# A change to a kernel

A Trainium2 kernel in raw Bass. Each change is traced through the code before it is run; then its result is given, and at the end why.

## The inputs

From the reference program:

~~~python
D_MODEL = 1024
BATCH = 1
SEQ = 128
DEPTH = 1
DEC_BATCH = 1
DEC_SEQ = 2048
PAST_LEN = 256
GRID_W = 64
NA_HEAD_DIM = 64
NA_WIDTH = D_MODEL // 2
NA_HEADS = NA_WIDTH // NA_HEAD_DIM
NA_KH_MAX = 8
NA_KW = 16
NA_QB = 16
NA_KC = min(GRID_W, NA_QB + NA_KW)
HG_DK = 64
HG_DV = 64
HG_WIDTH = D_MODEL // 4
HG_HEADS = HG_WIDTH // HG_DK
HG_CHUNK = 64
POOL_WINDOWS = (2, 4, 8, 16)
POOL_GROUPS = len(POOL_WINDOWS)
POOL_WIDTH = D_MODEL // 4
POOL_GROUP_DIM = POOL_WIDTH // POOL_GROUPS
MIX_WIDTH = NA_WIDTH + HG_WIDTH + POOL_WIDTH
IN_WIDTH = 3 * NA_WIDTH + 5 * HG_WIDTH + POOL_WIDTH
N_EXPERTS = 16
EXPERT_FF = 1024
EC_CAPACITY_FACTOR = 2
CTX_BLOCK = 128
EPS = 1e-6
NEG_BIG = -1e30
kernel_name = 'hybrid_na_hgrn2_pool_ec_diffusion_step'
_drawn_inputs = setup_inputs
def setup_inputs(seed: int = 0) -> dict:
    key = jax.random.key(seed)
    ks = jax.random.split(key, 24)
    D = D_MODEL
    def nrm(k, shape, s=1.0):
        return jax.random.normal(k, shape, jnp.float32) * s
    return {
        'x_prompt': nrm(ks[0], (BATCH, SEQ, D)),
        'x_sample': nrm(ks[1], (DEC_BATCH, DEC_SEQ, D)),
        'cache_na_k': nrm(ks[2], (DEC_BATCH, DEPTH, PAST_LEN, NA_HEADS, NA_HEAD_DIM)),
        'cache_na_v': nrm(ks[3], (DEC_BATCH, DEPTH, PAST_LEN, NA_HEADS, NA_HEAD_DIM)),
        'state_hgrn': nrm(ks[4], (DEC_BATCH, DEPTH, 2, HG_HEADS, HG_DK, HG_DV), 0.5),
        'c': nrm(ks[5], (DEC_BATCH, D)),
        'c_ctx': nrm(ks[6], (D,)),
        'ada_w': nrm(ks[7], (DEPTH, D, 6 * D), 0.5 * D ** -0.5),
        'ada_b': nrm(ks[8], (DEPTH, 6 * D), 0.02),
        'norm_pre_mix': 1.0 + nrm(ks[9], (DEPTH, D), 0.05),
        'norm_post_mix': 1.0 + nrm(ks[10], (DEPTH, D), 0.05),
        'norm_pre_ffn': 1.0 + nrm(ks[11], (DEPTH, D), 0.05),
        'norm_post_ffn': 1.0 + nrm(ks[12], (DEPTH, D), 0.05),
        'w_in': nrm(ks[13], (DEPTH, D, IN_WIDTH), D ** -0.5),
        'w_out': nrm(ks[14], (DEPTH, MIX_WIDTH, D), MIX_WIDTH ** -0.5),
        'na_rpb': nrm(ks[15], (DEPTH, NA_HEADS, 2 * NA_KH_MAX - 1, 2 * NA_KW - 1), 0.5),
        'hg_lb': nrm(ks[16], (DEPTH, 2, HG_WIDTH), 0.5),
        'hg_norm': 1.0 + nrm(ks[17], (DEPTH, HG_WIDTH), 0.05),
        'pool_w': nrm(ks[18], (DEPTH, POOL_GROUPS, POOL_GROUP_DIM, POOL_GROUP_DIM), POOL_GROUP_DIM ** -0.5),
        'pool_scale': 1.0 + nrm(ks[19], (DEPTH, POOL_WIDTH), 0.05),
        'w_router': nrm(ks[20], (DEPTH, D, N_EXPERTS), D ** -0.5),
        'w_gate': nrm(ks[21], (DEPTH, N_EXPERTS, D, EXPERT_FF), D ** -0.5),
        'w_up': nrm(ks[22], (DEPTH, N_EXPERTS, D, EXPERT_FF), D ** -0.5),
        'w_down': nrm(ks[23], (DEPTH, N_EXPERTS, EXPERT_FF, D), EXPERT_FF ** -0.5),
    }
def setup_inputs(seed=0):
    import zlib
    import numpy as np
    out = dict(_drawn_inputs(seed))
    spreads = {}
    factors = {'state_hgrn': 34.782, 'norm_post_ffn': 4.116, 'hg_norm': 2.873}
    for name, (base, spread) in spreads.items():
        noise = np.random.default_rng([zlib.crc32(name.encode()), seed]).standard_normal(out[name].shape)
        drawn = base * np.exp(spread * noise) if base else spread * noise
        out[name] = __import__('jax').numpy.asarray(drawn.astype(out[name].dtype))
    for name, factor in factors.items():
        out[name] = (out[name] * factor).astype(out[name].dtype)
    return out
~~~

## The kernel

This version passes the check below. Parts that the changes do not touch are left out, as marked.

~~~python
import numpy as np
import concourse.bass as bass
from concourse import mybir
from contextlib import ExitStack
F32 = mybir.dt.float32
F32R = mybir.dt.float32r
BF16 = mybir.dt.bfloat16
I32 = mybir.dt.int32
ALU = mybir.AluOpType
ACT = mybir.ActivationFunctionType
AX = mybir.AxisListType
P = 128
D = 1024
KD = D // P
N_LAT, N_CTX = 2048, 128
TILES = (N_LAT + N_CTX) // P
LAT_TILES = N_LAT // P
CTX_TILE = LAT_TILES
N_TOK = TILES * P
PAST = 256
HD = 64
NA_W, HG_W, POOL_W = 512, 256, 256
# ... lines 23 to 25 left out
E_N, FF = 16, 1024
CAP_LAT, CAP_CTX = 2 * N_LAT // E_N, 2 * N_CTX // E_N
NEG_BIG = -1e30
LAT, CTX = 0, 1
GRID_W, Q_COLS, K_COLS, SKEW_ROWS = 64, 16, 32, 23
# ... lines 31 to 45 left out
    def sb(self, name, shape, dt=F32):
        return self.stack.enter_context(self.nc.sbuf_tensor(name, shape, dt))
    def ps(self, name, shape=(P, 512), dt=F32):
        return self.stack.enter_context(self.nc.psum_tensor(name, list(shape), dt))
    def sem(self, name):
        self.sems.append(self.nc.alloc_semaphore(name))
        return self.sems[-1]
# ... lines 53 to 57 left out
            def _(pool):
                nc.gpsimd.memset(g.ident[:, :], 0.0).then_inc(s_fill, 1)
                nc.gpsimd.memset(g.ones[:, :], 1.0)
                nc.gpsimd.memset(g.eps[:, :], EPS)
                pool.wait_ge(s_fill, 1)
                nc.gpsimd.affine_select(out=g.ident[:, :], in_=g.ident[:, :], compare_op=ALU.not_equal, fill=1.0,
                                        base=0, pattern=[[-1, P]], channel_multiplier=1)
HG_MASKS = 12
POOL_MASKS = 24
MASKS = 2 * HG_MASKS + POOL_MASKS
# ... lines 68 to 70 left out
    sums, after, keep = hg_masks(masks, rev)
    def keep_if(ap, base, cm, pattern):
        link(nc.gpsimd.affine_select(out=ap, in_=ap, compare_op=ALU.is_ge, fill=0.0, base=base,
                                     pattern=pattern, channel_multiplier=cm))
# ... lines 75 to 84 left out
        S = P >> l
# ... lines 86 to 118 left out
    _, prev, nxt = pool_masks(masks)
    def keep_if(ap, base, cm, step):
        link(nc.gpsimd.affine_select(out=ap, in_=ap, compare_op=ALU.is_ge, fill=0.0, base=base,
                                     pattern=[[step, P]], channel_multiplier=cm))
# ... lines 123 to 136 left out
    cur, _, _ = pool_masks(masks)
# ... lines 138 to 144 left out
    link(nc.vector.scalar_tensor_tensor(out=cnt[:, 3, :], in0=cnt[:, 1, :], scalar=float(-w), in1=cnt[:, 2, :],
                                        op0=ALU.add, op1=ALU.add))
# ... lines 147 to 153 left out
def trunk_in(nc, g, a, out, gates, masks_d, q_d, k_d, v_d, hgp, pads, bias_q, bias_k, v_w):
# ... lines 155 to 161 left out
    LOADS, PLACES, H = 3, 3 * KD // 2, KD // 2
# ... lines 163 to 173 left out
        rest = held[:, MASKS * P:]
        band = rest[:, 0:4 * P].rearrange("p (n t) -> p n t", t=P)
        cnt = rest[:, 4 * P:8 * P].rearrange("p (n t) -> p n t", t=P)
# ... lines 177 to 198 left out
        ps = [m.ps(f"hp_ps{i}") for i in range(4)]
# ... lines 200 to 210 left out
        s_w = [m.sem(f"hp_w{i}") for i in range(LOADS)]
# ... lines 212 to 214 left out
        s_flip, s_low, s_ck, s_tab, s_vw = (m.sem("hp_" + x) for x in ("flip", "low", "ck", "tab", "vw"))
# ... lines 216 to 303 left out
        def high(k):
            return ex[:, k % 2, 0:columns(stores[k][0])].bitcast(F32R)
        def low(k):
            return res[:, k % 2, :, :].rearrange("p s c -> p (s c)")[:, 0:columns(stores[k][0])].bitcast(F32R)
# ... lines 308 to 417 left out
                def link(ins):
                    n[0] += 1
                    ins.then_inc(s_pc, 1)
                    pool.wait_ge(s_pc, n[0])
# ... lines 422 to 711 left out
                def link(ins):
                    k[0] += 1
                    ins.then_inc(s_dc, 1)
                    dve.wait_ge(s_dc, k[0])
# ... lines 716 to 817 left out
def hg_pass(nc, g, a, out, hgp, masks_d, rev, o_fwd):
    with Mem(nc) as m:
        hm = m.sb(f"hg_masks{rev}", [P, HG_MASKS, P])
        sums32, after32, keep = hg_masks(hm, rev)
        sums, after = m.sb(f"hg_sums{rev}", [P, 6, P], F32R), m.sb(f"hg_after{rev}", [P, P], F32R)
        order = [CTX_TILE] + (list(range(LAT_TILES))[::-1] if rev else list(range(LAT_TILES)))
        T, NS = len(order), 2 * len(order)
        R = 6
        NEAR, FAR = 2 * P, slice(2 * P, 3 * P)
        slot_lf = 3 if rev else 1
        rows = m.sb(f"hg_rows{rev}", [P, R, 5, HG_W])
# ... lines 829 to 839 left out
        S = [m.sb(f"hg_S{i}{rev}", [P, 2, P]) for i in range(2)]
# ... lines 841 to 845 left out
        pT, pX2, pO, pU = (m.ps(f"hg_p{x}{rev}") for x in ("T", "X2", "O", "U"))
        pA = m.ps(f"hg_pA{rev}", (P, 2, 512))
        pX1 = [m.ps(f"hg_pX1{i}{rev}") for i in range(2)]
        sem = lambda x: m.sem(f"hg_{x}_{rev}")
        s_in = [sem(f"in{i}") for i in range(R)]
        s_init, s_s0, s_masks, s_mr, s_zero = map(sem, ("init", "s0", "masks", "mr", "zero"))
        s_lh, s_ll, s_tr, s_qk, s_x1, s_x2, s_e2, s_exp = map(sem, ("lh", "ll", "tr", "qk", "x1", "x2", "e2", "exp"))
        s_w, s_k, s_a, s_am, s_as, s_o, s_u, s_st, s_oev = map(sem, ("w", "k", "a", "am", "as", "o", "u", "st", "oev"))
# ... lines 854 to 1156 left out
    first = KEY_ROWS * gk
# ... lines 1158 to 1162 left out
def attention(nc, g, a, out, bias_q, bias_k, q_d, k_d, v_d, v_w, sums_d):
    with Mem(nc) as m:
# ... lines 1165 to 1170 left out
        R = 8
        PT = m.sb("at_P", [P, R, 512])
        FQ = m.sb("at_bias_q", [P, 2, 2048])
# ... lines 1174 to 1184 left out
        MX = m.ps("at_MX", (P, 2, 512))
        SB = [m.ps(f"at_SB{i}") for i in range(3)]
        O = [m.ps(f"at_O{i}") for i in range(2)]
        PM = m.ps("at_PM")
        sem = lambda x: m.sem("at_" + x)
# ... lines 1190 to 1192 left out
        s_so = [sem(f"so{i}") for i in range(2)]
        s_log = sem("log")
        s_new, s_one, s_c, s_d, s_cap = map(sem, ("new", "one", "c", "d", "cap"))
# ... lines 1196 to 1247 left out
        def rows_of(h):
            return slice(HD * (h % 2), HD * (h % 2) + HD)
# ... lines 1250 to 1254 left out
        with nc.Block() as block:
# ... lines 1256 to 1342 left out
            def _(pool):
                n = [0]
                def link(ins):
                    n[0] += 1
                    ins.then_inc(s_c, 1)
                    pool.wait_ge(s_c, n[0])
# ... lines 1349 to 1352 left out
                nc.gpsimd.iota(fi[:, :], [[1, K_COLS]], base=0, channel_multiplier=0,
                               allow_small_or_imprecise_dtypes=True).then_inc(s_cap, 1)
# ... lines 1355 to 1408 left out
                def scale(u):
# ... lines 1410 to 1412 left out
                    if u % 5 < J_N:
                        grid = g.mixA[r, h // 2, 0:N_LAT].rearrange("p (r c) -> p r c", c=GRID_W)
                        dst = grid[:, :, Q_COLS * (u % 5):Q_COLS * (u % 5) + Q_COLS]
# ... lines 1416 to 1508 left out
            def _(act):
                def exps(z):
# ... lines 1511 to 1513 left out
                    if is_local(z):
                        act.wait_ge(s_bias, N_LOCAL[z + 1])
                        src = PT[:, z % R, 0:w]
                    else:
                        act.wait_ge(s_st, z + 1)
                        src = SB[z % 3][:, 0:w]
# ... lines 1520 to 1553 left out
            def _(dve):
                n = [0]
                def link(ins):
                    n[0] += 1
                    ins.then_inc(s_d, 1)
                    dve.wait_ge(s_d, n[0])
# ... lines 1560 to 1591 left out
                def block_max(u, i):
# ... lines 1593 to 1596 left out
                    if j == J_N:
                        src, dst, bias = MX[:, 0, 0:P], junk[:, 0, 0:P], FQ[:, 0, 384:384 + P]
                    else:
# ... lines 1600 to 1602 left out
                        src, dst = MX[:, :, 0:w], junk[:, :, 0:w]
# ... lines 1604 to 1627 left out
def mix_and_project(nc, g, a, gates, masks_d, hgp, x1_d, xn_d):
# ... lines 1629 to 1631 left out
    with Mem(nc) as m:
# ... lines 1633 to 1651 left out
        Y = [m.ps(f"op_Y{i}", (P, 2, 512)) for i in range(2)]
        T0, T1 = m.ps("op_T0"), m.ps("op_T1")
        pp, py = m.ps("po_pp", (P, 2, 256)), m.ps("po_py")
        sem = lambda x: m.sem("op_" + x)
        s_w, s_g, s_x, s_mh = sem("w"), sem("g"), [sem("x0"), sem("x1")], sem("mh")
        s_wo, s_wh, s_wl, s_mixh, s_ml = [sem("wo0"), sem("wo1")], sem("wh"), sem("wl"), sem("mix_high"), sem("mix_low")
        s_y, s_q1, s_r1, s_t1, s_x1, s_q2, s_r2, s_xn, s_c = map(sem, ("y", "q1", "r1", "t1", "x1d", "q2", "r2", "xn", "c"))
        s_T, s_ea, s_ed, s_lg, s_mx, s_ex, s_ri, s_af = map(sem, ("T", "ea", "ed", "lg", "mx", "ex", "ri", "af"))
# ... lines 1660 to 1667 left out
        with nc.Block() as block:
# ... lines 1669 to 1717 left out
            def _(pool):
                nc.gpsimd.memset(pw[:, :, :], 0.0).then_inc(s_wz, 1)
                nc.gpsimd.memset(mh[:, :], -0.5).then_inc(s_mh, 1)
                pool.wait_ge(s_mh, 1)
                k = 0
                for t in range(TILES):
                    for i, (done, ready) in enumerate(((s_q1, s_r1), (s_q2, s_r2))):
                        v = st[:, t % 2, i:i + 1]
                        pool.wait_ge(done, t + 1)
                        nc.gpsimd.tensor_scalar(v, v, 1.0 / D, EPS, ALU.mult, ALU.add).then_inc(s_c, 1)
                        k += 1
                        pool.wait_ge(s_c, k)
                        nc.gpsimd.tensor_tensor(v, v, mh[:, :], ALU.pow).then_inc(ready, 1)
            @block.tensor
            def _(pe):
                def means(t):
# ... lines 1734 to 1740 left out
                    for pr in range(2):
# ... lines 1742 to 1751 left out
                        for i, (rows, mat) in enumerate(terms):
                            last = nc.tensor.matmul(pp[:, pr, :].rearrange("p (w t) -> p w t", w=2), rows, mat, start=(i == 0), stop=(i == len(terms) - 1),
                                                    skip_group_check=True)
# ... lines 1755 to 1882 left out
            def _(dve):
# ... lines 1884 to 1951 left out
                for t in range(TILES + 1):
# ... lines 1953 to 1960 left out
                    if t < TILES:
                        normed(t)
                    if t + 5 < LAT_TILES:
# ... lines 1964 to 1973 stand in the diff
        spread, over = m.sb("ch_spread", [P, 3, P]), m.sb("ch_over", [P, 3 * P], BF16)
        same, alike = m.sb("ch_same", [P, E_N]), m.sb("ch_alike", [P, 2, 8, E_N], F32R)
        part, wide = m.sb("ch_part", [P, 2, 2], F32R), m.sb("ch_wide", [P, 2, P])
# ... lines 1977 to 2014 stand in the diff
                    nc.tensor.transpose(pt[:, i * P:(i + 1) * P], g.aff[:, 8 * i:8 * i + 8, :].rearrange("p t e -> p (t e)"), g.ident[:, :])
                nc.tensor.transpose(pt[0:E_N, 2 * P:3 * P], g.aff[:, CTX_TILE, :], g.ident[:, :]).then_inc(s_sp, 1)
                for r in range(BITS):
                    for i in range(2):
                        pe.wait_ge(s_m, 2 * r + i + 1)
                        last = nc.tensor.matmul(pc[:, 2 * i:2 * i + 2], alike[:, i].rearrange("p t e -> p (t e)"), part[:, i, :],
                                                start=True, stop=True, skip_group_check=True)
                    last.then_inc(s_cnt, 1)
                pe.wait_ge(s_wide, 1)
# ... lines 2024 to 2027 left out
                for t in range(LAT_TILES):
                    nc.tensor.matmul(pc[:, 0:E_N], one[:, :], mask[:, t, :], start=(t == 0), stop=(t == LAT_TILES - 1),
                                     skip_group_check=True)
                nc.tensor.matmul(pc[:, E_N:2 * E_N], one[:, :], mask[:, CTX_TILE, :], start=True,
                                 stop=True, skip_group_check=True).then_inc(s_cnt, 1)
                for r, x in enumerate((eq, chosen)):
                    pe.wait_ge(s_m, 2 * BITS + 2 + r)
                    nc.tensor.matmul(pp[:, 0:ALL], before[:, :], x[:, :, :].rearrange("p t e -> p (t e)"), start=True, stop=False,
                                     skip_group_check=True)
                    for d in range(1, LAT_TILES):
# ... lines 2038 to 2053 stand in the diff
                def link(ins):
                    k[0] += 1
# ... lines 2056 to 2063 stand in the diff
                    return x[:, 0:E_N].unsqueeze(1).to_broadcast([P, LAT_TILES, E_N])
                def count(i):
                    f, (n, c) = cand[:, :].bitcast(F32), ((P, slice(0, 2 * P)), (E_N, slice(2 * P, 3 * P)))[i]
                    v = spread[0:n].rearrange("p i t -> p (i t)")[:, c]
                    nc.vector.tensor_scalar(over[0:n, c], v, f[0:n, i:i + 1], 0.0, ALU.is_ge, ALU.add,
                                            accum_out=part[0:n, i, 0:1]).then_inc(s_m, 1)
# ... lines 2070 to 2089 left out
                compare(mask, thr, ALU.is_gt).then_inc(s_m, 1)
                compare(eq, thr, ALU.is_equal).then_inc(s_m, 1)
                dve.wait_ge(s_cnt, BITS + 1)
                nc.vector.tensor_scalar(need[:, 0:E_N], pc[:, 0:E_N], -1.0, float(CAP_LAT), ALU.mult, ALU.add)
                link(nc.vector.tensor_scalar(need[:, E_N:], pc[:, E_N:2 * E_N], -1.0, float(CAP_CTX), ALU.mult, ALU.add))
                dve.wait_ge(s_pre, 1)
                ppv = pp[:, 0:ALL].rearrange("p (t e) -> p t e", e=E_N)
                nc.vector.tensor_tensor(t0[:, 0:LAT_TILES, :], ppv[:, 0:LAT_TILES, :], per_expert(need), ALU.is_lt)
# ... lines 2098 to 2139 stand in the diff
    CHUNKS = 6
    CW = 2 * P
    LOADS, SPLITS = 3, 4
    AHEAD = SPLITS - 1
    UNITS = 2 * CHUNKS
    GROUPS = ((0, P), (P, P), (2 * P, CAP_CTX))
# ... lines 2146 to 2152 stand in the diff
        hs = m.sb("ex_hs", [P, 2, CAP])
# ... lines 2154 to 2223 stand in the diff
                    nc.gpsimd.tensor_copy(sel_out[0:CAP_CTX, 2:3], g.rows[0:CAP_CTX, 2:3, e]).then_inc(s_so, 1)
                    pool.wait_ge(s_so, e + 1)
                    for b in range(2):
                        pool.wait_ge(s_re[b], 3 * e + 3)
                    for i in range(3):
                        n = P if i < 2 else CAP_CTX
                        src = YR[:, i, :] if i < 2 else YC[:, :]
                        pool.indirect_dma_start(ff_d, bass.IndirectOffsetOnAxis(ap=sel_out[0:n, i:i + 1], axis=0), src, None,
                                                compute_op=ALU.add).then_inc(s_sc, 16)
                for e in range(E_N):
                    body(e, e == 0, e == E_N - 1)
                pool.wait_ge(s_sc, 48 * E_N)
# ... lines 2236 to 2240 left out
            def _(pe):
                def inputs(e, first, blocks=range(KD)):
                    pe.wait_ge(s_g, 48 * e + 48)
                    for k in blocks:
                        b = k % 2
                        if k >= 2:
                            pe.wait_ge(s_xe[b], (KD // 2) * e + k // 2)
                        elif not first:
# ... lines 2249 to 2255 stand in the diff
                    for b in range(2):
                        if i == 0:
                            pe.wait_ge(s_ye[b], (DB // 2) * e + DB // 2)
# ... lines 2259 to 2264 left out
                def body(e, first, last):
# ... lines 2266 to 2268 left out
                    for f in range(FB):
                        pe.wait_ge(s_low, UNITS * e + f + 1)
                        _, high, low = unit(f)
                        if f >= 2 or not first:
                            pe.wait_ge(s_h, FB * e + f - 1)
                        for i, ps in enumerate((G, U)):
                            for k in range(KD):
                                mm = product(ps[f % 2][:, 0:CAP], high[:, i, k, :], low[:, i, k, :], xsH[:, k, :], xsL[:, k, :],
                                             k == 0, k == KD - 1)
# ... lines 2278 to 2286 stand in the diff
                        _, high, low = unit(FB + d // 2)
                        c = slice((d % 2) * P, (d % 2 + 1) * P)
                        if d >= 2:
                            pe.wait_ge(s_ye[d % 2], (DB // 2) * e + d // 2)
# ... lines 2291 to 2296 stand in the diff
                        if not last and d < KD // 2 - 1:
                            inputs(e + 1, first, (2 * d + 2, 2 * d + 3))
                    if last:
                        for i in range(3):
                            outputs(e, i, KD // 2)
                over_experts(pe, body)
            def rows(e, i, b):
                n = P if i < 2 else CAP_CTX
                dst = YR[:, i, b * 512:(b + 1) * 512] if i < 2 else YC[:, b * 512:(b + 1) * 512]
                return dst, T[b][0:n, :], g.gatev[0:n, i, e:e + 1] if isinstance(e, int) else g.gatev[0:n, i, bass.ds(e, 1)]
            @block.scalar
            def _(act):
# ... lines 2309 to 2320 left out
                def outputs(e, i):
# ... lines 2322 to 2324 left out
                    dst, src, gate = rows(e, i, 0)
                    nc.scalar.activation(dst, src, ACT.Copy, scale=gate).then_inc(s_re[0], 1)
                def high(e, u, first, last):
                    if u >= UNITS:
                        if last:
                            return
                        e, u, first = e + 1, u - UNITS, False
                    q = u // 2
                    act.wait_ge(s_w[q % LOADS], 64 * e + 32 * (q // LOADS) + 32)
                    if u >= SPLITS:
                        act.wait_ge(s_gu, FB * e + u - SPLITS + 1)
                    elif not first:
                        act.wait_ge(s_dn, DB * e - DB + 2 * u + 2)
                    v, h, _ = unit(u)
# ... lines 2339 to 2346 stand in the diff
                        act.wait_ge(s_gu, FB * e + f + 1)
                        if f >= 2 or not first:
                            act.wait_ge(s_h, FB * e + f - 1)
                        nc.scalar.activation(sil[:, f % 2, :], G[f % 2][:, 0:CAP], ACT.Silu).then_inc(s_sil, 1)
# ... lines 2351 to 2367 left out
            def _(dve):
# ... lines 2369 to 2382 left out
                def outputs(e, i):
                    dve.wait_ge(s_ty, 6 * e + 2 * i + 2)
                    if i == 0 and not (isinstance(e, int) and e == 0):
                        dve.wait_ge(s_sc, 48 * e)
                    dst, src, gate = rows(e, i, 1)
                    nc.vector.tensor_scalar(dst, src, gate, None, ALU.mult).then_inc(s_re[1], 1)
                def low(e, u, last):
                    if u >= UNITS and last:
                        return
                    dve.wait_ge(s_high, UNITS * e + u + 1)
                    v, h, l = unit(u % UNITS)
# ... lines 2394 to 2401 stand in the diff
                        dve.wait_ge(s_sil, FB * e + f + 1)
                        if f == 0 and not first:
                            dve.wait_ge(s_dn, DB * e)
                        nc.vector.tensor_tensor(hs[:, f % 2, :], sil[:, f % 2, :], U[f % 2][:, 0:CAP], ALU.mult).then_inc(s_hv, 1)
                        dve.wait_ge(s_hv, FB * e + f + 1)
                        nc.vector.tensor_copy(hsH[:, f, :], hs[:, f % 2, :]).then_inc(s_hh, 1)
                        dve.wait_ge(s_hh, FB * e + f + 1)
# ... lines 2409 to 2414 stand in the diff
                        if d % 2 == 0:
                            low(e, FB + AHEAD + d // 2, last)
                        else:
# ... lines 2418 to 2420 left out
                            nc.vector.tensor_copy(yT[:, d, :], Y[1][:, 0:CAP]).then_inc(s_ye[1], 1)
# ... lines 2422 to 2427 left out
def finish(nc, g, gates, x1_d, ff_d, out):
    R = 4
    with Mem(nc) as m:
# ... lines 2431 to 2435 left out
        sem = lambda x: m.sem("fi_" + x)
        s_g, s_mh, s_q, s_c, s_r, s_t, s_y = map(sem, ("g", "mh", "q", "c", "r", "t", "y"))
# ... lines 2438 to 2442 left out
            def _(sp):
                sp.dma_start(G2[:, :, :], gates[1].partition_broadcast(P)).then_inc(s_g, 16)
                for t in range(TILES):
                    if t >= R:
                        sp.wait_ge(s_y, t - R + 1)
                    sp.dma_start(ff[:, t % R, :], ff_d[t * P:(t + 1) * P, :]).then_inc(s_in[t % R], 16)
                    sp.dma_start(x1[:, t % R, :], x1_d[t * P:(t + 1) * P, :]).then_inc(s_in[t % R], 16)
            @block.gpsimd
            def _(pool):
                nc.gpsimd.memset(mh[:, :], -0.5).then_inc(s_mh, 1)
                pool.wait_ge(s_mh, 1)
                for t in range(TILES):
                    v = st[:, t:t + 1]
                    pool.wait_ge(s_q, t + 1)
                    nc.gpsimd.tensor_scalar(v, v, 1.0 / D, EPS, ALU.mult, ALU.add).then_inc(s_c, 1)
                    pool.wait_ge(s_c, t + 1)
                    nc.gpsimd.tensor_tensor(v, v, mh[:, :], ALU.pow).then_inc(s_r, 1)
            @block.scalar
            def _(act):
                for t in range(TILES + 1):
                    if t < TILES:
                        act.wait_ge(s_in[t % R], 32 * (t // R + 1))
                        if t >= 1:
                            act.wait_ge(s_q, t)
                        nc.scalar.activation(sq[:, :], ff[:, t % R, :], ACT.Square, accum_out=st[:, t:t + 1]).then_inc(s_q, 1)
                    if t >= 1:
                        act.wait_ge(s_y, t)
                        act.dma_start(y_rows(t - 1), y[:, (t - 1) % R, :]).then_inc(s_o[(t - 1) % R], 16)
                for b in range(R):
                    act.wait_ge(s_o[b], 16 * ((TILES + R - 1 - b) // R))
            @block.vector
            def _(dve):
                dve.wait_ge(s_g, 16)
                for t in range(TILES):
                    b = t % R
                    dve.wait_ge(s_r, t + 1)
                    if t >= R:
                        dve.wait_ge(s_o[b], 16 * (t // R))
                    nc.vector.scalar_tensor_tensor(out=y[:, b, :], in0=ff[:, b, :], scalar=st[:, t:t + 1],
                                                   in1=G2[:, LAT if t < LAT_TILES else CTX, :], op0=ALU.mult, op1=ALU.mult).then_inc(s_t, 1)
                    dve.wait_ge(s_t, t + 1)
                    nc.vector.tensor_tensor(y[:, b, :], y[:, b, :], x1[:, b, :], ALU.add).then_inc(s_y, 1)
class Globals:
    pass
def program(nc, a, out):
    dram = lambda name, shape: nc.dram_tensor(name, shape, F32, kind="Internal").ap()
# ... lines 2489 to 2498 left out
    xn_d = dram("xn_rows", [N_TOK, D])
    ff_d = dram("ff_rows", [N_TOK, D])
    with Mem(nc) as m:
        g = Globals()
        g.ident = m.sb("ident", [P, P])
# ... lines 2504 to 2509 left out
        g.aff = m.sb("affinities", [P, TILES, E_N])
        g.rows = m.sb("chosen_rows", [P, 3, E_N], I32)
        g.gatev = m.sb("chosen_gates", [P, 3, E_N])
        with Mem(nc) as mm:
            g.mixA = mm.sb("mix_attention", [P, 4, N_TOK])
            attention(nc, g, a, out, bias_q, bias_k, q_d, k_d, v_d, v_w, sums_d)
            g.mixB = mm.sb("mix_rest", [P, 2, N_TOK])
            with Mem(nc) as mo:
                o_fwd = mo.sb("o_fwd", [P, TILES, HG_W])
# ... lines 2519 to 2525 stand in the diff
        'norm_pre_mix', 'norm_post_mix', 'norm_pre_ffn', 'norm_post_ffn', 'w_in', 'w_out', 'na_rpb',
        'hg_lb', 'hg_norm', 'pool_w', 'pool_scale', 'w_router', 'w_gate', 'w_up', 'w_down']
_OUTS = [('y_prompt', (1, N_CTX, D)), ('y_sample', (1, N_LAT, D)), ('nk', (1, 1, N_CTX, 8, HD)),
# ... lines 2529 to 2545 left out
~~~

## The check

Each version is built for the chip and then run in the instruction-level simulator with its race detector on. The run must end, and the outputs must be finite and agree with the reference within bounds. A version can fail by a data race, a semaphore race, a deadlock, NaN or inf, wrong values, a read of memory that it has not written, or a refusal by the build. The simulator fills memory that was never written with NaN and refuses most reads of bytes that still belong to an earlier tile.

## Change 1, to the kernel above

~~~diff
--- before.py
+++ after.py
@@ -1964,10 +1964,50 @@
                         row_low(t + 5)
                     if t >= 1:
                         soft(t - 1)
-def choose(nc, g, ff_d):
+class Lists:
+    pass
+def list_state(m):
+    L = Lists()
+    L.NP = 5
+    L.place, L.spot = m.sb("li_place", [P, TILES, E_N]), m.sb("li_spot", [P, TILES, E_N])
+    L.pay = m.sb("li_pay", [P, TILES, E_N, L.NP], BF16)
+    L.slot, L.OH = m.sb("li_slot", [P, P], BF16), m.sb("li_OH", [P, TILES, P], BF16)
+    L.halves, L.got = m.sb("li_halves", [P, TILES, 2, L.NP], BF16), m.sb("li_got", [P, 3, L.NP])
+    L.s_oh, L.s_l, L.s_got, L.s_le = (m.sem("li_" + x) for x in ("oh", "l", "got", "le"))
+    return L
+def of_expert(x, n):
+    return x[:, :, n:n + 1] if isinstance(n, int) else x[:, :, bass.ds(n, 1)]
+def list_marks(nc, dve, L, n):
+    if not (isinstance(n, int) and n == 0):
+        dve.wait_ge(L.s_l, n)
+    nc.vector.tensor_tensor(L.OH[:, :, :], L.slot[:, :].unsqueeze(1).to_broadcast([P, TILES, P]),
+                            of_expert(L.spot, n).to_broadcast([P, TILES, P]), ALU.is_equal)
+    pay = L.pay[:, :, n:n + 1, :] if isinstance(n, int) else L.pay[:, :, bass.ds(n, 1), :]
+    pay = pay.rearrange("p t e n -> p t (e n)")
+    for h, op in ((0, ALU.is_lt), (1, ALU.is_ge)):
+        last = nc.vector.scalar_tensor_tensor(out=L.halves[:, :, h, :], in0=of_expert(L.place, n).to_broadcast([P, TILES, L.NP]),
+                                              scalar=P + 0.5, in1=pay, op0=op, op1=ALU.mult)
+    last.then_inc(L.s_oh, 1)
+def list_products(nc, pe, L, pl, n):
+    pe.wait_ge(L.s_oh, n + 1)
+    if not (isinstance(n, int) and n == 0):
+        pe.wait_ge(L.s_got, n)
+    for t in range(LAT_TILES):
+        nc.tensor.matmul(pl[:, 0:2 * L.NP], L.OH[:, t, :], L.halves[:, t, :, :].rearrange("p h n -> p (h n)"),
+                         start=(t == 0), stop=(t == LAT_TILES - 1), skip_group_check=True)
+    nc.tensor.matmul(pl[:, 2 * L.NP:3 * L.NP], L.OH[:, CTX_TILE, :], L.halves[:, CTX_TILE, 0, :],
+                     start=True, stop=True, skip_group_check=True).then_inc(L.s_l, 1)
+def list_decode(nc, dve, g, L, pl, n):
+    dve.wait_ge(L.s_l, n + 1)
+    nc.vector.tensor_copy(L.got[:, :, :], pl[:, 0:3 * L.NP].rearrange("p (h n) -> p h n", n=L.NP)).then_inc(L.s_got, 1)
+    dve.wait_ge(L.s_got, n + 1)
+    nc.vector.scalar_tensor_tensor(out=of_expert(g.rows, n), in0=L.got[:, :, 1:2], scalar=float(P), in1=L.got[:, :, 0:1],
+                                   op0=ALU.mult, op1=ALU.add)
+    nc.vector.tensor_reduce(of_expert(g.gatev, n), L.got[:, :, 2:L.NP], AX.X, ALU.add).then_inc(L.s_le, 1)
+def choose(nc, g, ff_d, L, zero, s_clear, load, high, low, gather):
     LE, ALL = LAT_TILES * E_N, TILES * E_N
     BITS = 30
-    NP = 5
+    NP = L.NP
     with Mem(nc) as m:
         thr = m.sb("ch_thr", [P, 2 * E_N])
         cand, cut = m.sb("ch_cand", [P, 2], I32), m.sb("ch_cut", [P, 2], I32)
@@ -1977,38 +2017,40 @@
         one, before = m.sb("ch_one", [P, P], BF16), m.sb("ch_before", [P, P], BF16)
         mask, eq, chosen = (m.sb("ch_" + x, [P, TILES, E_N], BF16) for x in ("mask", "eq", "chosen"))
         need = m.sb("ch_need", [P, 2 * E_N])
-        t0, place = m.sb("ch_t0", [P, TILES, E_N]), m.sb("ch_place", [P, TILES, E_N])
-        slot = m.sb("ch_slot", [P, P], BF16)
-        OH = m.sb("ch_OH", [P, 2, TILES, P], BF16)
-        pay = m.sb("ch_pay", [P, TILES, E_N, NP], BF16)
-        halves = m.sb("ch_halves", [P, TILES, E_N, 2 * NP], BF16)
-        lists = m.sb("ch_lists", [P, 3, E_N, NP])
-        rowf = m.sb("ch_rowf", [P, 3, E_N])
-        pc, pp, pt = m.ps("ch_pc"), m.ps("ch_pp"), m.ps("ch_pt")
-        pl = [m.ps(f"ch_pl{i}") for i in range(2)]
+        t0, rest = m.sb("ch_t0", [P, TILES, E_N]), m.sb("ch_rest", [P, TILES, E_N])
+        pc, pp, pt, pl = m.ps("ch_pc"), m.ps("ch_pp"), m.ps("ch_pt"), m.ps("ch_pl")
         sem = lambda x: m.sem("ch_" + x)
-        s_k, s_cst, s_m, s_cnt, s_d, s_pre, s_oh, s_l, s_le = map(sem, ("k", "cst", "m", "cnt", "d", "pre", "oh", "l", "le"))
-        s_sp, s_wide, s_back = map(sem, ("sp", "wide", "back"))
-        zero = m.sb("ch_zero", [P, D])
-        s_z, s_zo = sem("z"), sem("zo")
+        s_k, s_cst, s_m, s_cnt, s_d, s_pre, s_sp, s_wide, s_back, s_pay, s_zo = map(
+            sem, ("k", "cst", "m", "cnt", "d", "pre", "sp", "wide", "back", "pay", "zo"))
         with nc.Block() as block:
             @block.sync
             def _(sp):
-                sp.wait_ge(s_z, 1)
+                load(sp)
+                sp.wait_ge(s_clear, 1)
                 sp.dma_start(ff_d.rearrange("(t p) d -> p t d", p=P), zero[:, :].unsqueeze(1).to_broadcast([P, TILES, D])).then_inc(s_zo, 16)
                 sp.wait_ge(s_zo, 16)
             @block.gpsimd
             def _(pool):
-                nc.gpsimd.memset(zero[:, :], 0.0).then_inc(s_z, 1)
+                nc.gpsimd.memset(zero[:, :], 0.0).then_inc(s_clear, 1)
                 nc.gpsimd.memset(one[:, :], 1.0)
                 nc.gpsimd.memset(before[:, :], 1.0).then_inc(s_k, 1)
-                nc.gpsimd.iota(slot[:, :], [[1, P]], base=0, channel_multiplier=0, allow_small_or_imprecise_dtypes=True)
-                nc.gpsimd.iota(pay[:, :, :, 0:1], [[0, ALL]], base=0, channel_multiplier=1, allow_small_or_imprecise_dtypes=True)
-                nc.gpsimd.iota(pay[:, :, :, 1:2], [[1, TILES], [0, E_N]], base=0, channel_multiplier=0,
+                nc.gpsimd.iota(L.slot[:, :], [[1, P]], base=1, channel_multiplier=0, allow_small_or_imprecise_dtypes=True)
+                nc.gpsimd.iota(L.pay[:, :, :, 0:1], [[0, ALL]], base=0, channel_multiplier=1, allow_small_or_imprecise_dtypes=True)
+                nc.gpsimd.iota(L.pay[:, :, :, 1:2], [[1, TILES], [0, E_N]], base=0, channel_multiplier=0,
                                allow_small_or_imprecise_dtypes=True).then_inc(s_k, 1)
                 pool.wait_ge(s_k, 2)
                 nc.gpsimd.affine_select(out=before[:, :], in_=before[:, :], compare_op=ALU.is_ge, fill=0.0, base=-1,
                                         pattern=[[1, P]], channel_multiplier=-1).then_inc(s_cst, 1)
+                nc.gpsimd.tensor_copy(L.pay[:, :, :, 2], g.aff[:, :, :]).then_inc(s_pay, 1)
+                pool.wait_ge(s_pay, 1)
+                nc.gpsimd.tensor_tensor(rest[:, :, :], g.aff[:, :, :], L.pay[:, :, :, 2], ALU.subtract).then_inc(s_pay, 1)
+                pool.wait_ge(s_pay, 2)
+                nc.gpsimd.tensor_copy(L.pay[:, :, :, 3], rest[:, :, :]).then_inc(s_pay, 1)
+                pool.wait_ge(s_pay, 3)
+                nc.gpsimd.tensor_tensor(L.pay[:, :, :, 4], rest[:, :, :], L.pay[:, :, :, 3], ALU.subtract).then_inc(s_pay, 1)
+                pool.wait_ge(L.s_le, 1)
+                pool.wait_ge(s_zo, 16)
+                gather(pool)
             @block.tensor
             def _(pe):
                 for i in range(2):
@@ -2038,16 +2080,12 @@
                         last = nc.tensor.matmul(pp[:, d * E_N:LE], one[:, :], x[:, 0:LAT_TILES - d, :].rearrange("p t e -> p (t e)"),
                                                 start=False, stop=(d == LAT_TILES - 1), skip_group_check=True)
                     last.then_inc(s_pre, 1)
-                for e in range(E_N):
-                    pe.wait_ge(s_oh, e + 1)
-                    if e >= 2:
-                        pe.wait_ge(s_le, e - 1)
-                    o = OH[:, e % 2]
-                    for t in range(LAT_TILES):
-                        nc.tensor.matmul(pl[e % 2][:, 0:2 * NP], o[:, t, :], halves[:, t, e, :],
-                                         start=(t == 0), stop=(t == LAT_TILES - 1), skip_group_check=True)
-                    nc.tensor.matmul(pl[e % 2][0:CAP_CTX, 2 * NP:3 * NP], o[:, CTX_TILE, 0:CAP_CTX], pay[:, CTX_TILE, e, :],
-                                     start=True, stop=True, skip_group_check=True).then_inc(s_l, 1)
+                for n in range(2):
+                    list_products(nc, pe, L, pl, n)
+            @block.scalar
+            def _(act):
+                for u in range(3):
+                    high(act, u)
             @block.vector
             def _(dve):
                 k = [0]
@@ -2056,8 +2094,7 @@
                     ins.then_inc(s_d, 1)
                     dve.wait_ge(s_d, k[0])
                 aff_l, aff_c = g.aff[:, 0:LAT_TILES, :], g.aff[:, CTX_TILE, :]
-                def compare(dst, thresholds, op):
-                    f = thresholds[:, :]
+                def compare(dst, f, op):
                     nc.vector.tensor_tensor(dst[:, 0:LAT_TILES, :], aff_l, f[:, 0:E_N].unsqueeze(1).to_broadcast([P, LAT_TILES, E_N]), op)
                     return nc.vector.tensor_tensor(dst[:, CTX_TILE, :], aff_c, f[:, E_N:2 * E_N], op)
                 def per_expert(x):
@@ -2098,42 +2135,19 @@
                 link(nc.vector.tensor_tensor(t0[:, CTX_TILE, :], ppv[:, CTX_TILE, :], need[:, E_N:], ALU.is_lt))
                 link(nc.vector.tensor_tensor(t0[:, :, :], t0[:, :, :], eq[:, :, :], ALU.mult))
                 nc.vector.tensor_tensor(chosen[:, :, :], t0[:, :, :], mask[:, :, :], ALU.add).then_inc(s_m, 1)
-                link(nc.vector.tensor_copy(pay[:, :, :, 2], g.aff[:, :, :]))
-                link(nc.vector.tensor_tensor(place[:, :, :], g.aff[:, :, :], pay[:, :, :, 2], ALU.subtract))
-                link(nc.vector.tensor_copy(pay[:, :, :, 3], place[:, :, :]))
-                link(nc.vector.tensor_tensor(pay[:, :, :, 4], place[:, :, :], pay[:, :, :, 3], ALU.subtract))
+                dve.wait_ge(s_m, 2 * BITS + 3)
                 dve.wait_ge(s_pre, 2)
-                link(nc.vector.scalar_tensor_tensor(out=place[:, :, :], in0=ppv, scalar=1.0, in1=chosen[:, :, :], op0=ALU.add, op1=ALU.mult))
-                link(nc.vector.tensor_scalar(place[:, :, :], place[:, :, :], -1.0, None, ALU.add))
-                over_cap = place[:, :, :].unsqueeze(3).to_broadcast([P, TILES, E_N, NP])
-                for h, op in ((0, ALU.is_lt), (1, ALU.is_ge)):
-                    nc.vector.scalar_tensor_tensor(out=halves[:, :, :, h * NP:(h + 1) * NP], in0=over_cap, scalar=P - 0.5, in1=pay[:, :, :, :],
-                                                   op0=op, op1=ALU.mult)
-                link(nc.vector.tensor_scalar(t0[:, :, :], place[:, :, :], P - 0.5, -float(P), ALU.is_ge, ALU.mult))
-                link(nc.vector.tensor_tensor(place[:, :, :], place[:, :, :], t0[:, :, :], ALU.add))
-                def decode(e):
-                    dve.wait_ge(s_l, e + 1)
-                    pv = pl[e % 2]
-                    nc.vector.tensor_copy(lists[:, 0:2, e, :], pv[:, 0:2 * NP].rearrange("p (h n) -> p h n", n=NP))
-                    nc.vector.tensor_copy(lists[0:CAP_CTX, 2, e, :], pv[0:CAP_CTX, 2 * NP:3 * NP]).then_inc(s_le, 1)
-                for e in range(E_N):
-                    if e >= 2:
-                        dve.wait_ge(s_l, e - 1)
-                    for t in range(LAT_TILES):
-                        nc.vector.tensor_scalar(OH[:, e % 2, t, :], slot[:, :], place[:, t, e:e + 1], None, ALU.is_equal)
-                    nc.vector.tensor_scalar(OH[:, e % 2, CTX_TILE, 0:CAP_CTX], slot[:, 0:CAP_CTX], place[:, CTX_TILE, e:e + 1], None,
-                                            ALU.is_equal).then_inc(s_oh, 1)
-                    if e >= 1:
-                        decode(e - 1)
-                decode(E_N - 1)
-                dve.wait_ge(s_le, E_N)
-                for h, n in ((slice(0, 2), P), (slice(2, 3), CAP_CTX)):
-                    l = lists[0:n, h]
-                    link(nc.vector.scalar_tensor_tensor(out=rowf[0:n, h], in0=l[:, :, :, 1], scalar=float(P), in1=l[:, :, :, 0],
-                                                        op0=ALU.mult, op1=ALU.add))
-                    link(nc.vector.tensor_copy(g.rows[0:n, h], rowf[0:n, h]))
-                    link(nc.vector.tensor_tensor(g.gatev[0:n, h], l[:, :, :, 2], l[:, :, :, 3], ALU.add))
-                    link(nc.vector.tensor_tensor(g.gatev[0:n, h], g.gatev[0:n, h], l[:, :, :, 4], ALU.add))
+                link(nc.vector.scalar_tensor_tensor(out=L.place[:, :, :], in0=ppv, scalar=1.0, in1=chosen[:, :, :], op0=ALU.add, op1=ALU.mult))
+                link(nc.vector.tensor_scalar(t0[:, :, :], L.place[:, :, :], P + 0.5, -float(P), ALU.is_ge, ALU.mult))
+                link(nc.vector.tensor_tensor(L.spot[:, :, :], L.place[:, :, :], t0[:, :, :], ALU.add))
+                dve.wait_ge(s_pay, 4)
+                list_marks(nc, dve, L, 0)
+                low(dve, 0)
+                list_decode(nc, dve, g, L, pl, 0)
+                list_marks(nc, dve, L, 1)
+                low(dve, 1)
+                list_decode(nc, dve, g, L, pl, 1)
+                low(dve, 2)
 def experts(nc, g, a, xn_d, ff_d):
     CAP = CAP_LAT + CAP_CTX
     FB, DB = FF // P, D // P
@@ -2146,7 +2160,51 @@
     with Mem(nc) as m:
         W = m.sb("ex_w", [P, LOADS, 4 * KD * P])
         WH, WL = m.sb("ex_whigh", [P, SPLITS, 2 * KD * P], F32R), m.sb("ex_wlow", [P, SPLITS, 2 * KD * P], F32R)
-        XG, XC = m.sb("ex_XG", [P, 2, D]), m.sb("ex_XC", [CAP_CTX, D])
+        XG, XC = m.sb("ex_XG", [P, 2, D]), m.sb("ex_XC", [P, D])
+        sel_in, sel_out = m.sb("ex_sel_in", [P, 3], I32), m.sb("ex_sel_out", [P, 3], I32)
+        L = list_state(m)
+        sem = lambda x: m.sem("ex_" + x)
+        s_w = [sem(f"w{i}") for i in range(LOADS)]
+        s_high, s_low, s_si, s_g, s_zero = map(sem, ("high", "low", "si", "g", "zero"))
+        def unit(u):
+            w, parts = W[:, u // 2 % LOADS, :], (WH[:, u % SPLITS, :], WL[:, u % SPLITS, :])
+            if u < FB:
+                return (w.rearrange("p (i k c) -> p i k c", i=2, c=CW)[:, :, :, (u % 2) * P:(u % 2 + 1) * P],
+                        *(x.rearrange("p (i k c) -> p i k c", i=2, c=P) for x in parts))
+            return (w.rearrange("p (f c) -> p f c", c=2 * CW)[:, :, (u % 2) * CW:(u % 2 + 1) * CW],
+                    *(x.rearrange("p (f c) -> p f c", c=CW) for x in parts))
+        def load(sp, e, q):
+            rows_of = lambda w: a[w][0, e].rearrange("(k p) n -> p k n", p=P)
+            for i in range(2):
+                if q < CHUNKS - 2:
+                    dst = W[:, q % LOADS, :].rearrange("p (i k c) -> p i k c", i=2, c=CW)[:, i]
+                    src = rows_of(("w_gate", "w_up")[i])[:, :, q * CW:(q + 1) * CW]
+                else:
+                    h = slice(i * FB // 2, (i + 1) * FB // 2)
+                    c = (q - CHUNKS + 2) * 2 * CW
+                    dst = W[:, q % LOADS, :].rearrange("p (f c) -> p f c", c=2 * CW)[:, h]
+                    src = rows_of("w_down")[:, h, c:c + 2 * CW]
+                sp.dma_start(dst, src).then_inc(s_w[q % LOADS], 16)
+        def first_loads(sp):
+            for q in range(LOADS):
+                load(sp, 0, q)
+        def first_high(act, u):
+            act.wait_ge(s_w[u // 2], 32)
+            v, h, _ = unit(u)
+            nc.scalar.activation(h, v, ACT.Copy).then_inc(s_high, 1)
+        def first_low(dve, u):
+            dve.wait_ge(s_high, u + 1)
+            v, h, l = unit(u)
+            nc.vector.tensor_tensor(l, v, h, ALU.subtract).then_inc(s_low, 1)
+        def gather(pool, e):
+            nc.gpsimd.tensor_copy(sel_in[:, 0:2], g.rows[:, 0:2, e])
+            nc.gpsimd.tensor_copy(sel_in[0:CAP_CTX, 2:3], g.rows[0:CAP_CTX, 2:3, e]).then_inc(s_si, 1)
+            pool.wait_ge(s_si, e + 1)
+            for i in range(3):
+                n = P if i < 2 else CAP_CTX
+                dst = XG[:, i, :] if i < 2 else XC[0:CAP_CTX, :]
+                pool.indirect_dma_start(dst, None, xn_d, bass.IndirectOffsetOnAxis(ap=sel_in[0:n, i:i + 1], axis=0)).then_inc(s_g, 16)
+        choose(nc, g, ff_d, L, XC, s_zero, first_loads, first_high, first_low, lambda pool: gather(pool, 0))
         xs = m.sb("ex_xs", [P, 4, CAP])
         xsH, xsL = m.sb("ex_xs_high", [P, KD, CAP], F32R), m.sb("ex_xs_low", [P, KD, CAP], F32R)
         sil = m.sb("ex_silu", [P, 2, CAP])
@@ -2154,70 +2212,44 @@
         hsH, hsL = m.sb("ex_hs_high", [P, FB, CAP], F32R), m.sb("ex_hs_low", [P, FB, CAP], F32R)
         yT = m.sb("ex_yT", [P, DB, CAP])
         YR, YC = m.sb("ex_YR", [P, 2, D]), m.sb("ex_YC", [CAP_CTX, D])
-        sel_in, sel_out = m.sb("ex_sel_in", [P, 3], I32), m.sb("ex_sel_out", [P, 3], I32)
         G = [m.ps(f"ex_G{i}") for i in range(2)]
         U = [m.ps(f"ex_U{i}") for i in range(2)]
         Y = [m.ps(f"ex_Y{i}") for i in range(2)]
         T = [m.ps(f"ex_T{i}") for i in range(2)]
-        sem = lambda x: m.sem("ex_" + x)
-        s_w = [sem(f"w{i}") for i in range(LOADS)]
-        s_high, s_low, s_xl, s_hv, s_hh = sem("high"), sem("low"), sem("xl"), sem("hv"), sem("hh")
+        pl = Y[0][:, CAP:CAP + 3 * L.NP]
+        s_xl, s_hv, s_hh = sem("xl"), sem("hv"), sem("hh")
         s_gu, s_sil, s_h, s_tx, s_dn, s_ty = map(sem, ("gu", "sil", "h", "tx", "dn", "ty"))
         s_xe = [sem("xe0"), sem("xe1")]
         s_ye = [sem("ye0"), sem("ye1")]
         s_re = [sem("re0"), sem("re1")]
-        s_si, s_so, s_g, s_sc = sem("si"), sem("so"), sem("g"), sem("sc")
+        s_so, s_sc = sem("so"), sem("sc")
         def over_experts(eng, body):
             body(0, True, False)
             body(1, False, False)
-            with eng.Fori(2, E_N - 1) as e:
+            with eng.Fori(2, E_N - 2) as e:
                 body(e, False, False)
+            body(E_N - 2, False, False)
             body(E_N - 1, False, True)
-        def unit(u):
-            w, parts = W[:, u // 2 % LOADS, :], (WH[:, u % SPLITS, :], WL[:, u % SPLITS, :])
-            if u < FB:
-                return (w.rearrange("p (i k c) -> p i k c", i=2, c=CW)[:, :, :, (u % 2) * P:(u % 2 + 1) * P],
-                        *(x.rearrange("p (i k c) -> p i k c", i=2, c=P) for x in parts))
-            return (w.rearrange("p (f c) -> p f c", c=2 * CW)[:, :, (u % 2) * CW:(u % 2 + 1) * CW],
-                    *(x.rearrange("p (f c) -> p f c", c=CW) for x in parts))
+        def lists_left(e):
+            return not isinstance(e, int) or e + 2 < E_N
         with nc.Block() as block:
             @block.sync
             def _(sp):
                 def body(e, first, last):
-                    rows_of = lambda w: a[w][0, e].rearrange("(k p) n -> p k n", p=P)
-                    for q in range(CHUNKS):
+                    for q in range(LOADS if first else 0, CHUNKS):
                         if q >= LOADS:
                             sp.wait_ge(s_low, UNITS * e + 2 * (q - LOADS) + 2)
-                        elif not first:
+                        else:
                             sp.wait_ge(s_low, UNITS * e - UNITS + 2 * (q + LOADS) + 2)
-                        for i in range(2):
-                            if q < CHUNKS - 2:
-                                dst = W[:, q % LOADS, :].rearrange("p (i k c) -> p i k c", i=2, c=CW)[:, i]
-                                src = rows_of(("w_gate", "w_up")[i])[:, :, q * CW:(q + 1) * CW]
-                            else:
-                                h = slice(i * FB // 2, (i + 1) * FB // 2)
-                                c = (q - CHUNKS + 2) * 2 * CW
-                                dst = W[:, q % LOADS, :].rearrange("p (f c) -> p f c", c=2 * CW)[:, h]
-                                src = rows_of("w_down")[:, h, c:c + 2 * CW]
-                            sp.dma_start(dst, src).then_inc(s_w[q % LOADS], 16)
+                        load(sp, e, q)
                 over_experts(sp, body)
             @block.gpsimd
             def _(pool):
-                def gather(e, first):
-                    if not first:
-                        pool.wait_ge(s_tx, KD * e)
-                    nc.gpsimd.tensor_copy(sel_in[:, 0:2], g.rows[:, 0:2, e])
-                    nc.gpsimd.tensor_copy(sel_in[0:CAP_CTX, 2:3], g.rows[0:CAP_CTX, 2:3, e]).then_inc(s_si, 1)
-                    pool.wait_ge(s_si, e + 1)
-                    for i in range(3):
-                        n = P if i < 2 else CAP_CTX
-                        dst = XG[:, i, :] if i < 2 else XC[:, :]
-                        pool.indirect_dma_start(dst, None, xn_d, bass.IndirectOffsetOnAxis(ap=sel_in[0:n, i:i + 1], axis=0)).then_inc(s_g, 16)
                 def body(e, first, last):
-                    if first:
-                        gather(0, True)
                     if not last:
-                        gather(e + 1, False)
+                        pool.wait_ge(s_tx, KD * e + KD)
+                        pool.wait_ge(L.s_le, e + 2)
+                        gather(pool, e + 1)
                     if not first:
                         pool.wait_ge(s_sc, 48 * e)
                     nc.gpsimd.tensor_copy(sel_out[:, 0:2], g.rows[:, 0:2, e])
@@ -2249,7 +2281,7 @@
                             pe.wait_ge(s_re[b], 3 * e - 3)
                         for i, (c, n) in enumerate(GROUPS):
                             src = XG[:, i, k * P:(k + 1) * P] if i < 2 else XC[:, k * P:(k + 1) * P]
-                            last = nc.tensor.transpose(T[b][:, c:c + n], src, g.ident[0:n, 0:n])
+                            last = nc.tensor.transpose(T[b][:, c:c + P], src, g.ident[:, :])
                         last.then_inc(s_tx, 1)
                 def outputs(e, i, inputs_out):
                     c, n = GROUPS[i]
@@ -2278,9 +2310,10 @@
                         mm.then_inc(s_gu, 1)
                         if not first and f < 3:
                             outputs(e - 1, f, KD)
+                        if f == 5 and lists_left(e):
+                            list_products(nc, pe, L, pl, e + 2)
                     if not last:
                         inputs(e + 1, first, (0, 1))
-                    pe.wait_ge(s_h, FB * e + FB)
                     for d in range(DB):
                         if d % 2 == 0:
                             pe.wait_ge(s_low, UNITS * e + FB + d // 2 + 1)
@@ -2291,6 +2324,8 @@
                         elif not first:
                             pe.wait_ge(s_ye[d % 2], (DB // 2) * e)
                         for f in range(FB):
+                            if d == 0:
+                                pe.wait_ge(s_h, FB * e + f + 1)
                             mm = product(Y[d % 2][:, 0:CAP], high[:, f, c], low[:, f, c], hsH[:, f, :], hsL[:, f, :],
                                          f == 0, f == FB - 1)
                         mm.then_inc(s_dn, 1)
@@ -2339,8 +2374,6 @@
                     nc.scalar.activation(h, v, ACT.Copy).then_inc(s_high, 1)
                 def body(e, first, last):
                     if first:
-                        for u in range(AHEAD):
-                            high(0, u, True, False)
                         inputs(0, True)
                     for f in range(FB):
                         high(e, f + AHEAD, first, last)
@@ -2394,8 +2427,6 @@
                     nc.vector.tensor_tensor(l, v, h, ALU.subtract).then_inc(s_low, 1)
                 def body(e, first, last):
                     if first:
-                        for u in range(AHEAD):
-                            low(0, u, False)
                         inputs(0, True)
                     for f in range(FB):
                         low(e, f + AHEAD, last)
@@ -2409,6 +2440,10 @@
                         nc.vector.tensor_tensor(hsL[:, f, :], hs[:, f % 2, :], hsH[:, f, :], ALU.subtract).then_inc(s_h, 1)
                         if not first and f < 3:
                             outputs(e - 1, f)
+                        if f == 3 and lists_left(e):
+                            list_marks(nc, dve, L, e + 2)
+                        if f == 6 and lists_left(e):
+                            list_decode(nc, dve, g, L, pl, e + 2)
                     if not last:
                         inputs(e + 1, False, (0, 1))
                     for d in range(DB):
@@ -2519,7 +2554,6 @@
                 hg_pass(nc, g, a, out, hgp, masks_d, 0, o_fwd)
                 hg_pass(nc, g, a, out, hgp, masks_d, 1, o_fwd)
             mix_and_project(nc, g, a, gates, masks_d, hgp, x1_d, xn_d)
-        choose(nc, g, ff_d)
         experts(nc, g, a, xn_d, ff_d)
         finish(nc, g, gates, x1_d, ff_d, out)
 _INS = ['x_prompt', 'x_sample', 'cache_na_k', 'cache_na_v', 'state_hgrn', 'c', 'c_ctx', 'ada_w', 'ada_b',
~~~

### Trace

1. The diff, in order.
 - New `Lists`, `list_state`, `list_marks`, `list_products` and `list_decode`. They use SBUF `li_*` and semaphores `s_oh`, `s_l`, `s_got`, `s_le`.
 - `choose` takes callbacks. Its constants and buffers shrink, `zero` becomes `XC`, and Pool builds `pay` under `s_pay`. PE and DVE make two lists, and ACT makes three `high` units.
 - `compare` takes `f` directly. Places now start at 1.
 - `experts`: `XC` grows to [P, D]. `unit`, `load`, `gather` and the first loads move before `choose`. `pl` becomes `Y[0][:, CAP:CAP + 3 * L.NP]`. The loop ends at `E_N - 2`.
 - Pool waits on `s_tx` and `L.s_le`. Transposes are full width.
 - PE gets `list_products` at f == 5. The wait `s_h >= FB*e + FB` becomes one wait per f at d == 0.
 - ACT and DVE lose their first units. DVE gets marks at f == 3 and decode at f == 6.

2. Space. W is 48 KiB, WH and WL 64, XG and XC 12. The later expert buffers are xs 4352, xsH/xsL 17408, sil and hs 4352, hsH/hsL 17408, yT 8704, YR and YC 12288 bytes. The new lists are 1088 + 1088 + 2720 + 256 + 4352 + 340 + 60 = 9904. With sel_in and sel_out the sum is 201416 bytes. The Trainium skill's SBUF page gives about 208 KiB usable, which is 212992. The printed globals (ident, aff, rows, gatev) take under 2 KiB; the rest are left out, so about 9 KiB remains for them. PSUM is eight banks after `choose` closes.

3. Does the new numbering choose the right tokens? `place = (pp + 1) * chosen` is 0 for unselected tokens and 1 to 256 for selected ones. `spot` subtracts 128 where place >= 128.5, and `slot` runs 1 to 128. Unselected 0 matches no slot; place 129 gives spot 1 in half 1. Context places 1 to 16 fall in half 0, and the rows above 16 of that product are zeros. Row = 128 * tile + partition is exact. The values agree with the old lists.

4. Is `chosen` complete before the place product? `s_m` gets 60 from the rounds, then 61, 62 and 63; `dve.wait_ge(s_m, 2 * BITS + 3)` is 63. `pay` is complete at `s_pay` 4, and each Pool step waits on the one before it. The iotas precede `pool.wait_ge(s_k, 2)`. Covered.

5. Lists in `choose`. DVE marks 0 (`s_oh` 1), PE products 0 (`s_l` 1), DVE decode 0 (`s_got` 1, `s_le` 1). Marks 1 waits `s_l` 1; products 1 waits `s_oh` 2 and `s_got` 1. Between them `low` waits `s_high`, which ACT raises after `s_w[u // 2]` reaches 32 (u = 0, 1, 2 use q = 0, 0, 1). No cycle.

6. Is `XC` overwritten while it is still the zero source? Pool waits `s_zo` 16 before `gather`. The memset fills all 128 rows and the gather fills 16, so the full transposes read zeros elsewhere. They write `T[b][:, 256:384]`, inside a 2 KiB bank. This holds.

7. Expert-stage counters. SP for e = 0 starts at q = 3 and waits `s_low` 2, already met by three. ACT's next unit is 3, raising `s_high` to 4, and DVE waits for 4. For e = 5, Pool waits `s_tx` 48 and `s_le` 7, then gathers expert 6, whose list was decoded during expert 4. `s_tx` 48 also frees XG and `sel_in`. The loop covers e = 2 to 13, so lists reach 15; bodies 14 and 15 make none.

8. Can the lists deadlock? In body e, DVE marks e + 2 at f = 3 after `s_l` e + 2, set in the previous body. PE at f = 5 waits `s_oh` e + 3, and DVE at f = 6 waits `s_l` e + 3. Neither side needs a later step of the other, so the waits always resolve.

9. Who else uses Y[0] when `list_products` writes it? Columns 272 to 286 share the bank with `Y[0][:, 0:CAP]`. The previous expert's last read of Y[0] must be over. At f == 0 PE runs `outputs(e - 1, 0, KD)`, whose `i == 0` branch waits `s_ye[b] >= 4e`. No Y group is open, so the start flag's clearing harms no sum. Closed on this side.

10. Is DVE's read of `pl` over before PE next writes Y[0] at d = 0? For e = 5, DVE at f = 6 does the subtraction that raises `s_h` to 47, and only then runs `list_decode`: the wait on `s_l` 8 and the copy from `pl`. PE's f = 7 waits `s_h >= FB * e + f - 1` = 46, set at DVE f = 5. `inputs(e + 1, first, (0, 1))` waits `s_g`, whose chain goes back to list e + 1, decoded in the previous body, and waits `s_re` from outputs of e - 1, issued by f = 2.

11. At d = 0 PE waits `s_low >= 12e + 9`, unit 8, made at DVE f = 5, and `s_ye[0] >= 4e`, which is old. Then `pe.wait_ge(s_h, FB * e + f + 1)` asks 41 for f = 0 and 47 for f = 6. All seven are satisfiable before the copy. Only f = 7 asks 48, raised after decode. The removed `s_h >= 48` before the d loop would have come after the decode on DVE's queue.

12. So matmuls for f = 0 to 6 write Y[0] columns 0 to 271 with no order against DVE's read of columns 272 to 286. The columns are disjoint, but the Trainium skill's PSUM page states that a TensorE write and a VectorE read of one bank and quadrant collide even at different columns, and that guarding must be by bank. In time DVE usually finishes first, since PE's f = 7 is long, but no semaphore enforces it. The pair recurs in every body from 0 to 13.

13. Remaining places. hsH and hsL reads at d = 0 are covered by the per-f wait, and d >= 1 follows f = 7. `got` is protected for PE by `s_got`. Gates for e reach ACT through `s_le`, `s_g` and PE's counts. The operands are DVE reading one PSUM tensor and Pool in SBUF only, both legal.

14. Forecast: values, counters and memory hold up. The one unclosed place is the Y[0] bank between `list_decode` and the first down-projection products, a bank conflict that nothing orders. A detector that compares only bytes, or only actual overlap in time, could miss it, so a pass keeps some weight.

Verdict before the run: it fails with a data race (chance of passing: 40 in 100).

### Result

The version failed with a data race.

~~~text
PsumBankConflict: PSUM bank conflict (core 0): PE WRITE(ex_Y0) and the earlier DVE READ(ex_Y0) both use PSUM bank 4, partitions 0-31, and nothing orders them: the earlier instruction is DVE instruction #2520 and engine PE is only synchronized with DVE instructions through #2515.
Prior Instruction I-26136 : DVE TensorCopy wait:S[li_l]>=3 out=[dt.float32@li_got_set:[[15, 128], [1, 15]]] in=[dt.float32@ex_Y0_set+272:[[512, 128], [1, 15]]]  update:S[li_got]++1
Current Instruction I-22366 :  PE Matmult wait:S[ex_h]>=1 out=[dt.float32@ex_Y0_set:[[512, 128], [1, 272]]] in=[dt.float32r@ex_hs_high_set:[[2176, 128], [1, 272]], dt.float32r@ex_whigh_set:[[8192, 128], [1, 128]]] start_tensor_calc=True stop_tensor_calc=False tile_size=(128, 128) tile_position=(0, 0) 
~~~

## Trying a fix

Step 12 found this fault. DVE `TensorCopy`, waiting `li_l` >= 3, is `list_decode` of list 2 in body 0. The PE `Matmult`, waiting `ex_h` >= 1, opens Y[0]. PE must wait for that copy's `L.s_got` increment, count `e + 3`.

~~~diff
--- before.py
+++ after.py
@@ -2315,4 +2315,6 @@
                     if not last:
                         inputs(e + 1, first, (0, 1))
+                    if lists_left(e):
+                        pe.wait_ge(L.s_got, e + 3)
                     for d in range(DB):
                         if d % 2 == 0:
~~~

`list_decode` of n raises `s_got` to n + 1, so list e + 2 gives e + 3 once DVE has read bank 4. That copy needs only `s_l` from PE's f = 5 and DVE's own earlier steps, so no cycle arises. Bodies 14 and 15 skip the wait, as `s_got` stops at 16. No memory is added. A conflict hidden behind this one, perhaps through a left-out line, is the remaining risk. Chance of passing: 87 in 100.

The patched version passed the check.

The run confirms that ordering PE behind the decode copy removes the reported conflict, with no deadlock and correct values; the patched version was not run on a chip. The patch cures the fault. It gives up the overlap of the decode copy with the first seven f steps at d = 0 in bodies 0 to 13. It keeps the per-f waits, but in those bodies only the one for f = 7 still asks for a DVE step later than the copy; bodies 14 and 15 keep the whole split. The printed code shows no second place to mend.

## Why change 1 failed

The deciding rule comes from the message and the PSUM skill page: a PE write and a DVE read of one bank on the same 32-partition quadrant must be ordered, even on disjoint columns. Before the change the lists had their own banks and finished in `choose`, ahead of the experts' products. On a chip such an overlap raises PSUM_COLLISION and mostly corrupts the read, so the list can be read wrong if the two overlap in time; this was not run.

The trace in hindsight. One remark in step 13 is false: PE never touches `got`, and what its `s_got` wait in `list_products` protects is DVE's read of `pl`. Steps 10 to 12 decided the case and hold. The doubt in step 14 that a detector comparing only bytes might miss disjoint columns is settled: this one objects by bank and partitions. The remark in step 12 that DVE usually finishes first rests on a guess about timing, which no run measured. The space sum of step 2 recounts to 201416 bytes, but its margin rests on globals that are left out.

To carry over. When a change puts a small result in the unused columns of a PSUM bank, check that the reader's copy out of the bank is ordered before the next TensorE write to any column of that bank on the same 32-partition quadrants. Look first at any wait that the change splits or removes, since it may be what would have ordered the two.
